# A change to a kernel

A Trainium2 kernel in Tile. Each change is traced through the code before it is run; then its result is given, and at the end why.

## The inputs

From the reference program:

~~~python
D_MODEL = 1024
BATCH = 1
SEQ = 256
DEPTH = 1
PLE_DIM = 256
CHUNK = 128
A_GROUPS = 8
A_GROUP_DIM = D_MODEL // A_GROUPS
A_WIDTH = A_GROUPS * A_GROUP_DIM
B_HEADS = 8
B_QK_DIM = 64
B_V_DIM = 2 * B_QK_DIM
B_QK_WIDTH = B_HEADS * 2 * B_QK_DIM
B_WIDTH = B_HEADS * B_V_DIM
Q_BLOCK = 128
ROPE_THETA = 10000.0
LN_EPS = 1e-5
RMS_EPS = 1e-5
DEEPNORM_ALPHA = (2 * DEPTH) ** 0.25
DEEPNORM_BETA = (8 * DEPTH) ** -0.25
IN_SIZES = (A_WIDTH, A_WIDTH, A_WIDTH, B_QK_WIDTH, B_QK_WIDTH, B_WIDTH, B_WIDTH, D_MODEL, D_MODEL)
IN_WIDTH = sum(IN_SIZES)
IN_OFFSETS = tuple(int(o) for o in np.cumsum(IN_SIZES)[:-1])
B_V_OFFSET = 3 * A_WIDTH + 2 * B_QK_WIDTH
MLA_HEADS = 8
MLA_Q_LORA = 256
MLA_KV_LORA = 128
MLA_NOPE = 64
MLA_ROPE = 32
MLA_V = 64
MLA_QK = MLA_NOPE + MLA_ROPE
MLA_WIDTH = MLA_HEADS * MLA_V
FOX_HEADS = 8
FOX_HEAD_DIM = 64
FOX_WIDTH = FOX_HEADS * FOX_HEAD_DIM
IN_COLS = MLA_Q_LORA + MLA_KV_LORA + MLA_ROPE + 3 * FOX_WIDTH + FOX_HEADS + 2 * D_MODEL
def setup_inputs(seed=0):
    out = dict(first_inputs(seed))
    for name, value in second_inputs(seed + 1).items():
        if name != "x":
            out[name + "_2"] = value
    return out
def setup_inputs(seed=0):
    import zlib
    import numpy as np
    out = dict(_drawn_inputs(seed))
    spreads = {}
    factors = {'a_ln_g': 5.131,
     'a_ln_b': 5.83,
     'a_b_s': 2.785,
     'b_lam_k1': 8.0,
     'b_lam_q2': 8.0,
     'b_subln_g': 6.486,
     'g_mix_norm_2': 3.579,
     'g_q_lat_2': 8.0,
     'g_kv_lat_2': 6.692,
     'g_final_2': 7.84,
     'g_ffn_norm_2': 2.908}
    for name, (base, spread) in spreads.items():
        noise = np.random.default_rng([zlib.crc32(name.encode()), seed]).standard_normal(out[name].shape)
        drawn = base * np.exp(spread * noise) if base else spread * noise
        out[name] = __import__('jax').numpy.asarray(drawn.astype(out[name].dtype))
    for name, factor in factors.items():
        out[name] = (out[name] * factor).astype(out[name].dtype)
    return out
~~~

## The kernel

This version passes the check below. Parts that the changes do not touch are left out, as marked.

~~~python
import math
from collections import deque
from contextlib import ExitStack
import numpy as np
import concourse.bass as bass
import concourse.tile as tile
from concourse import mybir
from concourse._compat import with_exitstack
F32 = mybir.dt.float32
F32R = mybir.dt.float32r
BF16 = mybir.dt.bfloat16
I32 = mybir.dt.int32
AF = mybir.ActivationFunctionType
OP = mybir.AluOpType
AX = mybir.AxisListType
PSUM = bass.MemoryType.PSUM
P = 128
D = 1024
KT = 8
NEG = -1.0e30
ALPHA = 2.0 ** 0.25
LAM_INIT = 0.8 - 0.6
NSLOT = 22
FINE = 6
NE = 64
FIXED = 6
HEAVY = 32
# ... lines 28 to 30 left out
def dram(ap, offset, dims):
    return bass.AP(tensor=ap.tensor, offset=ap.offset + offset, ap=dims)
MOD_AT = {12, 13, 15, 17, 20, 22, 25, 27, 30, 31, 34, 37, 40, 42, 45, 47, 49, 64, 66, 68, 70, 72, 74, 76}
class Lazy:
    def __init__(self, b, *what):
        self.b, self.what, self.t, self.pending = b, what, None, False
    def get(self):
        assert not self.pending, self.what
        if self.t is None:
# ... lines 40 to 43 left out
class Slab:
    def __init__(self, pieces, kts, cols, uses):
        self.pieces, self.kts, self.cols, self.uses = pieces, kts, cols, uses
        self.raw = self.hi = self.lo = None
        self.split = 0
class Builder:
    def __init__(self, ctx, tc):
        self.tc, self.nc = tc, tc.nc
        self.slot_pool = ctx.enter_context(tc.tile_pool(name="slots", bufs=1))
        self.keep = ctx.enter_context(tc.tile_pool(name="keep", bufs=1))
        self.work_ctx = ctx.enter_context(ExitStack())
        self.early = self.work_ctx.enter_context(tc.tile_pool(name="early", bufs=1))
        self.work = self.work_ctx.enter_context(tc.tile_pool(name="work", bufs=2))
        self.psum = ctx.enter_context(tc.tile_pool(name="psum", bufs=1, space=PSUM))
        self.acc_banks, self.aux_banks = deque([0, 1, 2]), deque([3, 4, 5, 6, 7])
        self.free_slots = deque(range(NSLOT))
        self.held = {}
        self.uid = 0
        self.loads = deque()
        self.reserve = 0
        self.late_reserve = 3
        self.waiting, self.max_waiting = 0, 5
# ... lines 66 to 72 stand in the diff
        self.smalls = deque()
        self.extras, self.hold, self.quiet, self.beats = deque(), False, False, 0
        self.extra = deque()
        self.ordered = False
    def name(self, s):
        self.uid += 1
        return f"{s}_{self.uid}"
    def slot(self, shape, dtype, name):
        n = self.free_slots.popleft()
        pool = self.slot_pool if n < NSLOT else self.work
        t = pool.tile(shape, dtype, tag=f"slot{n}", name=self.name(name), bufs=1)
        self.held[id(t)] = (n, t)
# ... lines 85 to 87 left out
    def free(self, *tiles):
        for t in tiles:
            t = t.get() if isinstance(t, Lazy) else t
            n, _ = self.held.pop(id(t))
            self.free_slots.append(n)
# ... lines 93 to 96 left out
    def tmp(self, shape, dtype, tag):
# ... lines 98 to 100 left out
        kind, bufs = ("tiny", 12) if size <= 16 else ("small", 6) if size <= 64 else ("medium", 3) if size <= 128 else ("large", 4) if size <= 512 else ("huge", 2)
        if self.fixed:
            kind, bufs = tag, self.fixed.get(tag, 2)
        return self.work.tile(shape, dtype, tag=kind, name=self.name(tag), bufs=bufs)
    def next_work(self, fixed, more):
# ... lines 106 to 108 left out
        self.work = self.work_ctx.enter_context(self.tc.tile_pool(name="work2", bufs=2, reuse_waits="tile"))
    def _bank(self, n):
        return self.psum.tile([P, 512], F32, tag=f"bank{n}", name=self.name(f"bank{n}"))
    def bank(self):
        self.aux_banks.rotate(-1)
        return self._bank(self.aux_banks[-1])
# ... lines 115 to 131 left out
    def add_slab(self, slab):
        first = self.n_slabs < FINE
        between = self.between if self.n_slabs == 0 else {}
        def load():
            slab.raw = self.slot([P, slab.kts, slab.cols], F32, "raw")
            slab.at = self.beats
            self.waiting += 1
            for src, c0, c1 in slab.pieces:
                if first:
                    for k in range(slab.kts):
                        self.nc.sync.dma_start(slab.raw[:, k, c0:c1], src[:, k])
                        if k in between:
                            between[k]()
                else:
                    self.nc.sync.dma_start(slab.raw[:, :, c0:c1], src)
        self.loads.append((load, False))
        for k in range(slab.kts):
            self.pieces.append((slab, k))
# ... lines 150 to 155 left out
    def piece(self, force=False):
        slab, k = self.pieces[0]
        nc = self.nc
        if slab.raw is None or not force and self.beats - slab.at < 4:
            return False
        if k == 0:
            if self.pairs >= self.max_pairs or len(self.free_slots) < 2:
                return False
            self.pairs += 1
            if slab.kts * slab.cols <= D:
                slab.tiles = [self.slot([P, 2, slab.kts, slab.cols], F32R, "hi_lo")]
                slab.hi, slab.lo = slab.tiles[0][:, 0], slab.tiles[0][:, 1]
            else:
# ... lines 169 to 176 stand in the diff
            self.waiting -= 1
        self.pieces.popleft()
        return True
    def need(self, slab):
        while slab.split < slab.kts:
            self.pump()
            while not self.piece(True):
                assert self.pairs < self.max_pairs and self.free_slots and self.loads, f"no room to split a weight slab: {self.pairs} {len(self.free_slots)} {[t.name for _, t in self.held.values()]}"
                self.pump(force=True)
    def unit(self, slab, t, act, k0, kt_all, outs, done=None, lo_last=False):
        nc = self.nc
        self.need(slab)
        steps = [(k, o, a, w) for k in range(slab.kts) for o in range(len(outs)) for a, w in ((0, slab.hi), (0, slab.lo), (1, slab.hi))]
        if lo_last == "w":
            steps.sort(key=lambda step: step[3] is slab.lo)
        elif lo_last:
            steps.sort(key=lambda step: step[2])
        left = [3 * slab.kts] * len(outs)
        for i, (k, o, a, w) in enumerate(steps):
            ps, c0, n = outs[o]
            left[o] -= 1
            stop = k0 + slab.kts == kt_all and left[o] == 0
            if t is None:
                nc.tensor.matmul(ps, w[:, k, c0:c0 + n], act[a][:, k0 + k], start=(k0 == 0 and i == 0), stop=stop, skip_group_check=True)
            else:
                nc.tensor.matmul(ps, act[a][:, k0 + k, t * P:(t + 1) * P], w[:, k, c0:c0 + n],
                                 start=(k0 == 0 and left[o] == 3 * slab.kts - 1), stop=stop)
            if (i + 1) % (3 * len(outs)) == 0:
                if done and i + 1 == len(steps):
                    done()
                self.beat()
        slab.uses -= 1
        if slab.uses == 0:
            self.free(*slab.tiles)
            self.pairs -= 1
    def beat(self):
# ... lines 213 to 216 left out
        for s in ready[:2]:
            n = next(s[0], StopIteration)
            self.streams.remove(s)
            if n is not StopIteration:
# ... lines 221 to 230 left out
    def banks(self, n_acc):
        self.acc_banks, self.aux_banks = deque(range(n_acc)), deque(range(n_acc, 8))
# ... lines 233 to 240 left out
    def finish(self, gen):
        self.streams = [s for s in self.streams if s[0] is not gen]
# ... lines 243 to 249 left out
                if 0 <= i - s < n:
                    stage(items[i - s])
                yield gap
    def rsqrt(self, out, in_, mul, eps):
        nc = self.nc
# ... lines 255 to 261 stand in the diff
            ps = self.bank()
            for j in range(n):
                f = k_src + k + j
                c = src[:, f::kts] if contiguous else src[:, f * P:(f + 1) * P]
                nc.tensor.transpose(ps[:, j * P:(j + 1) * P], c, self.ident)
# ... lines 267 to 274 stand in the diff
        for k in range(0, kts, 4):
            n = min(4, kts - k)
            ps = self.bank()
            for j in range(n):
                nc.tensor.transpose(ps[:, j * P:(j + 1) * P], src[:, k + j::kts], self.ident)
            val = self.tmp([P, n, P], F32, "val")
            h = hi[:, k:k + n, t * P:(t + 1) * P]
            l = lo[:, k:k + n, t * P:(t + 1) * P]
            for on_act in (True, False):
                for j in range(n):
                    i = ps[:, j * P:(j + 1) * P]
                    sc = scale[:, k + j:k + j + 1]
                    if shift is None and on_act:
                        nc.scalar.activation(h[:, j], i, AF.Copy, scale=sc)
                    elif shift is None:
                        nc.vector.tensor_scalar(val[:, j], i, sc, None, op0=OP.mult)
                    elif on_act:
                        nc.scalar.activation(h[:, j], i, AF.Identity, scale=sc, bias=shift[:, k + j:k + j + 1])
                    else:
                        nc.vector.tensor_scalar(val[:, j], i, sc, shift[:, k + j:k + j + 1], op0=OP.mult, op1=OP.add)
            nc.vector.tensor_tensor(l, val, h.bitcast(F32), op=OP.subtract)
            yield
@with_exitstack
def tile_block(ctx: ExitStack, tc: tile.TileContext, a: dict, out: bass.AP, taps=None):
    nc = tc.nc
    b = Builder(ctx, tc)
    ctx.enter_context(tc.manual_schedule())
# ... lines 302 to 305 left out
    ones = b.const([P, P], F32, "ones")
    nc.gpsimd.memset(ones, 1.0)
    b.ident = ident = b.const([P, P], F32, "ident")
    nc.gpsimd.affine_select(ident, ones, pattern=[[-1, P]], compare_op=OP.is_equal, fill=0.0, base=0, channel_multiplier=1)
# ... lines 310 to 317 left out
    x_sb = b.slot([P, 2, D], F32, "x")
    x_in = a["x"][0].rearrange("(t p) d -> p t d", p=P)
    def load_x(t, c, n=1):
        cc = slice(c * 512, (c + n) * 512)
        nc.sync.dma_start(x_sb[:, t, cc], x_in[:, t, cc])
    load_x(0, 0)
    b.between = {1: lambda: load_x(1, 0), 3: lambda: (load_x(0, 1), load_x(1, 1))}
    warm = b.bank()
    def warm_up(n):
        for _ in range(n):
            nc.tensor.matmul(warm[:, :P], ones, ident, start=True, stop=True, skip_group_check=True)
    warm_up(5)
    shelf = b.slot([P, 2, D], F32, "shelf")
    gate_m = shelf[:, 0]
    gate_f = b.const([P, D], F32, "gate_f")
    def room(lo, hi, tile=gate_f, **dims):
        v = tile[:, lo:hi]
        return v.rearrange(f"p ({' '.join(dims)} x) -> p {' '.join(dims)} x", **dims) if dims else v
    smalls = []
    def small(shape, dtype, name, *srcs, slow=False, keep=False, at=None):
        t = at if at is not None else (b.const if keep else b.dense)(shape, dtype, name)
        for i, src in enumerate(srcs):
            dst = t if len(srcs) == 1 else t[:, i]
            smalls.append((lambda dst=dst, src=src: nc.sync.dma_start(dst, src, **({"allow_slow_non_contiguous": True} if slow else {}))))
        return t
    def by_feature(name, lo, n):
        return a[name][0, lo:lo + n].rearrange("(p k) -> p k", p=P)
    pos_i = small([P, 2], I32, "pos_i", a["positions"][0].rearrange("(t p) -> p t", p=P), slow=True)
    c_col = small([P, KT], F32, "c_col", by_feature("c_2", 0, D))
# ... lines 347 to 353 stand in the diff
    b_f = small([P, 8], F32, "b_f", dram(a["b_forget_2"], 0, [[0, P], [1, 8]]))
    g_ffn = small([P, KT], F32, "g_ffn", by_feature("g_ffn_norm_2", 0, D))
    b_r = small([P, NE], F32, "b_r", dram(a["b_router_2"], 0, [[0, P], [1, NE]]), at=room(896, 960, shelf[:, 1]))
    freq = b.dense([P, 32], F32, "freq")
    for i in range(32):
# ... lines 359 to 361 left out
    cos_t, sin_t = room(512, 640, a=2), room(640, 768, a=2)
    def tables(pos, fr, cosv, sinv):
# ... lines 364 to 377 left out
        nc.scalar.activation(s_h, ang, AF.Sin, scale=0.5)
        nc.scalar.activation(c_h, mag, AF.Sin, bias=half_pi, scale=-0.5)
# ... lines 380 to 385 left out
    cos_2, sin_2 = room(768, 832, shelf[:, 1], t=2), room(832, 896, shelf[:, 1], t=2)
    w_in = a["w_in"][0]
    plan = {}
    def plan_slab(key, pieces, kts, cols, uses=2):
        slab = Slab(pieces, kts, cols, uses)
        plan.setdefault(key, []).append(slab)
        b.add_slab(slab)
    def plan_load(shape, name, parts, late=False):
        t = b.lazy(shape, F32, name)
        t.pending = True
        def load():
            t.pending = False
            for dst, src in parts:
                nc.sync.dma_start(dst(t.get()), src)
        b.loads.append((load, late))
        return t
    def plan_rows(name, srcs):
        return plan_load([P, 2, D], name, [(lambda t, i=i: t[:, i], dram(src, off, [[0, P], [1, D]])) for i, (src, off) in enumerate(srcs)])
    def rows(w, kt_all, contiguous):
        return w.rearrange("(p k) n -> p k n" if contiguous else "(k p) n -> p k n", p=P)
    def plan_gemm(keys, w, c0s, cols, kt_all, contiguous=False):
        v = rows(w, kt_all, contiguous)
        for keyset in keys:
            for k in range(0, kt_all, 4):
                n = min(4, kt_all - k)
                for key in keyset:
                    c0 = c0s[key]
# ... lines 413 to 438 stand in the diff
    def mod_ready(blk):
        while len(mod_streams) <= blk:
            b.run_extra()
        for m in mod_streams[:blk + 1]:
            b.finish(m)
    def mod_slab(blk, k):
        box = {}
        def load():
            box["raw"] = b.slot([P, 2 * D], F32, "wm")
            box["at"] = b.beats
            b.waiting += 1
            nc.sync.dma_start(box["raw"], w_mod[:, k, blk * 2 * D:(blk + 1) * 2 * D])
        def step(j, force=False):
            if "raw" not in box or not force and b.beats - box["at"] < 10:
                return False
            if k == 0 and j == 0:
                if not b.free_slots:
                    return False
                mod_acc[blk] = b.slot([P, 2 * D], F32, "mod_acc")
            d = mod_acc[blk][:, j * 512:(j + 1) * 512]
            r = box["raw"][:, j * 512:(j + 1) * 512]
            if k == 0:
                nc.vector.tensor_scalar(d, r, c_col[:, 0:1], None, op0=OP.mult)
            else:
                nc.vector.scalar_tensor_tensor(d, r, c_col[:, k:k + 1], d, op0=OP.mult, op1=OP.add)
            if j == 3:
                b.free(box["raw"])
                b.waiting -= 1
                if k == KT - 1:
                    mod_streams.append(b.stream(mod_finish(blk)))
# ... lines 469 to 475 left out
    b.extra = deque(mod_slab(blk, k) for blk in range(3) for k in range(KT))
    bs = room(0, D, g=8)
    cs = {}
    for key, c0 in (("q", 3072), ("k", 4096), ("v", 5120), ("za", 2048), ("zb", 6144), ("ga", 7168), ("gb", 8192), ("va", 1024), ("ua", 0)):
# ... lines 480 to 483 left out
        if key == "ua":
            b.loads.append((lambda: nc.sync.dma_start(bs, dram(a["a_b_s"], 0, [[0, P], [P, 8], [1, P]])), False))
# ... lines 486 to 495 left out
    w2v = rows(a["w_in_2"][0], KT, True)
    for k in (0, 4):
        plan_slab(("lat", 0), [(w2v[:, k:k + 4, 0:416], 0, 416), (w2v[:, k:k + 4, 1952:1960], 416, 424)], 4, 424)
    for key, c0 in (("fq", 416), ("fk", 928), ("fv", 1440), ("qup", None), ("Gb", 2984), ("Ga", 1960)):
        if key == "qup":
            plan_slab("qup", [(rows(a["w_q_up_2"][0], 2, True), 0, 768)], 2, 768)
            plan_slab("kvup", [(rows(a["w_kv_up_2"][0], 1, True), 0, 1024)], 1, 1024)
# ... lines 503 to 511 left out
    w_r = room(0, KT * NE, shelf[:, 1], k=KT)
    b.loads.append((lambda: nc.sync.dma_start(w_r, rows(a["w_router_2"][0], KT, True)), False))
    cs["w2", 0], cs["w2", 1] = 0, 512
    plan_gemm([[("w2", 0), ("w2", 1)]], a["w_out_2"][0], cs, 512, KT)
    sh_w = [plan_load([P, KT, 256], n, [(lambda t: t, rows(a[f"w_sh_{n}_2"][0], KT, True))]) for n in ("gate", "up")]
# ... lines 517 to 520 left out
    groups, at = [], {"H": 0, "L": HEAVY}
    for kind in GROUPS:
        n, cap = (2, 64) if kind == "H" else (4, 32)
        groups.append([(at[kind], n, cap), (at[kind] + n, n, cap)])
        at[kind] += 2 * n
    assert at == {"H": HEAVY, "L": NE}
    steps = [step for g in groups for step in g]
    places = {}
    def plan_step(step, what, halves=1):
        r0, n_e, _ = step
        n = (D if what == "d" else KT) // halves
        def load(j, i):
# ... lines 533 to 535 left out
            src = {"g": w_eg, "u": w_eu, "d": w_ed}[what]
            if r < FIXED:
                src = src[r]
            else:
# ... lines 540 to 542 left out
                src = src[bass.ds(places[r], 1)].rearrange("o p k n -> (o p) k n")
            t = experts[r, what]
            part = (slice(None), slice(None), slice(j * n, (j + 1) * n)) if what == "d" else (slice(None), slice(j * n, (j + 1) * n))
            nc.sync.dma_start(t[part], src[part])
# ... lines 547 to 549 left out
    for u, step in enumerate(steps):
        if u == SH_AT - 2:
            y_sh = b.lazy([P, 2, 512], F32, "y_sh")
            b.loads.append((y_sh.get, True))
            sh_d = plan_load([P, 2, D], "down", [(lambda t: t, rows(a["w_sh_down_2"][0], 2, True))], True)
# ... lines 555 to 559 left out
    class Gemm:
        def __init__(self, key, cols, kt_all, act, post, by_feature=False):
            self.by_feature = by_feature
# ... lines 563 to 565 left out
        def unit(self, i, t, lo_last=False):
            if self.ps[t] is None:
                self.ps[t] = b.acc_bank()
            ps = self.ps[t][:, :self.cols]
            last = i == len(self.slabs) - 1
            outs = [(ps, 0, self.cols)]
            if self.by_feature:
                outs = [(ps[:, 2 * P * j:2 * P * (j + 1)], P * (2 * t + j), P) for j in range(2)]
            b.unit(self.slabs[i], None if self.by_feature else t, self.act, 4 * i, self.kt_all, outs, (lambda: self.post(t, ps)) if last else None, lo_last)
        def run(self, tiles=(0, 1), lo_last=False):
            for i in range(len(self.slabs)):
                for t in tiles:
                    self.unit(i, t, lo_last if i == 0 else False)
    def slot_r(name, kts=KT):
        return b.lazy([P, kts, 2 * P], F32R, name)
    xT = (slot_r("xTh"), slot_r("xTl"))
    q_sb = b.lazy([P, 2, D], F32, "q")
    k_sb = b.lazy([P, 2, D], F32, "k")
    def rope_post(dst, c):
        def post(t, ps):
            v = ps.rearrange("p (h d) -> p h d", d=64)
            m1 = b.tmp([P, 8, 64], F32, "m1")
            m2 = b.tmp([P, 8, 64], F32, "m2")
# ... lines 589 to 595 stand in the diff
    def raw_post(dst, c):
        def post(j, ps):
            nc.scalar.copy(features(dst, c, j), ps)
        return post
    def copy_post(dst, c):
        def post(t, ps):
            nc.scalar.copy(dst[:, t, c * 512:(c + 1) * 512], ps)
# ... lines 603 to 607 left out
    for _ in b.split_T(x_sb[:, 0], 0, *xT, 4):
        pass
    warm_up(3)
    def rest_of_x():
        yield from b.split_T(x_sb[:, 1], 1, *xT, 4)
        yield 1
        yield from b.split_T(x_sb[:, 0], 0, *xT, 4, 4, 4)
        yield 1
        yield from b.split_T(x_sb[:, 1], 1, *xT, 4, 4, 4)
    b.stream(rest_of_x(), 1)
    def early():
        tables(pos_i, freq, cos_t, sin_t)
# ... lines 620 to 626 stand in the diff
    wsT = gate_m.rearrange("p (g n) -> p g n", g=8)
    def prep_ws():
        ws_m = b.slot([P, 8, P], F32, "ws_m")
        nc.gpsimd.affine_select(ws_m, ws_raw.get(), pattern=[[0, 8], [-1, P]], compare_op=OP.is_ge, fill=0.0, base=0, channel_multiplier=1)
        b.free(ws_raw)
        yield 10
        for j in range(2):
            ps = b.bank()
            for g in range(4):
                nc.tensor.transpose(ps[:, g * P:(g + 1) * P], ws_m[:, 4 * j + g], ident)
            nc.scalar.copy(wsT[:, 4 * j:4 * j + 4], ps.rearrange("p (g s) -> p g s", g=4))
            yield
        b.free(ws_m)
# ... lines 640 to 642 left out
    def prep_p():
        for t in range(2):
            yield from b.split_T(p_sb[:, t], t, *pT, 2)
        b.free(p_sb)
    neg_lam = b.dense([P, 1], F32, "neg_lam")
    def prep_lam():
# ... lines 649 to 653 left out
        nc.vector.tensor_tensor(neg_lam, sm[:, 1:2], sm[:, 0:1], op=OP.subtract)
        nc.vector.tensor_scalar(neg_lam, neg_lam, -LAM_INIT, None, op0=OP.add)
# ... lines 656 to 659 left out
    za = b.lazy([P, 2 * D], F32, "za")
    gza = [Gemm(("za", c), 512, KT, xT, raw_post(za, c), True) for c in range(2)]
    for i, g in enumerate(gq + gk):
# ... lines 663 to 666 left out
        g.run(lo_last="w" if i == 0 else False)
    qT = b.lazy([P, 8, 2 * P], F32, "qT")
    kT = b.lazy([P, 8, 2 * P], F32, "kT")
    def head_T(src, dst, scale):
        for t in range(2):
            for j in range(2):
                ps = b.bank()
                for h in range(4):
                    c = (4 * j + h) * P
                    nc.tensor.transpose(ps[:, h * P:(h + 1) * P], src[:, t, c:c + P], ident)
                nc.scalar.mul(dst[:, 4 * j:4 * j + 4, t * P:(t + 1) * P], ps.rearrange("p (h n) -> p h n", h=4), scale)
                yield
        b.free(src)
    def prep_qk():
        yield from head_T(q_sb, qT, 0.125)
        yield from head_T(k_sb, kT, 1.0)
    s_qk = b.stream(prep_qk())
    for g in gv:
        g.run()
    b.finish(s_qk)
    b.finish(s_lam)
    o_sb = b.lazy([P, 2, D], F32, "o")
    ssq = b.dense([P, 2, 8], F32, "ssq")
    dh = {}
    def diff_scores(h):
        sc = [b.bank(), b.bank()]
# ... lines 693 to 717 left out
    def diff_T(h):
        mixd, rec = dh[h]
        ps = b.bank()
# ... lines 721 to 723 left out
        nc.scalar.copy(aT, ps[:, :384])
        dh[h] = aT, rec
    def diff_out(h):
        aT, rec = dh.pop(h)
        ps = b.bank()
# ... lines 729 to 732 left out
        for t in range(2):
            oh = o_sb[:, t, h * P:(h + 1) * P]
# ... lines 735 to 737 left out
    def attention1():
        yield from b.skewed(range(8), (diff_scores, diff_T, diff_out), 3)
        b.free(qT, kT, gv_sb)
    s_att = b.stream(attention1())
    zb = b.lazy([P, 2, D], F32, "zb")
    gzb = [Gemm(("zb", c), 512, KT, xT, copy_post(zb, c)) for c in range(2)]
    for g in gza:
        g.run()
    def sig_post(dst, c):
        def post(t, ps):
            nc.scalar.activation(dst[:, t, c * 512:(c + 1) * 512], ps, AF.Sigmoid)
        return post
    def gate_post(dst, c):
        def post(j, ps):
            nc.scalar.activation(features(dst, c, j), ps, AF.Sigmoid)
# ... lines 753 to 756 left out
    gga = [Gemm(("ga", c), 512, KT, xT, gate_post(sga, c), True) for c in range(2)]
    for g in gzb:
        g.run()
    def silu(z):
        for t in range(2):
            for j in range(2):
# ... lines 763 to 769 stand in the diff
    b.finish(s_att)
    s_zb = b.stream(silu(zb))
    ggb[0].run()
    b.finish(s_zb)
    s_za = b.stream(silu(za))
    rs_o = b.dense([P, 2, 8], F32, "rs_o")
    ybT = (slot_r("ybTh"), slot_r("ybTl"))
# ... lines 777 to 787 stand in the diff
            yield
            nc.vector.tensor_tensor(o_sb[:, t], o_sb[:, t], zb[:, t], op=OP.mult)
# ... lines 790 to 796 stand in the diff
    va = b.lazy([P, 2, D], F32, "va")
    va_st = b.dense([P, 2, 2, 6], F32, "va_st")
    def va_post(c):
        def post(t, ps):
            d = va[:, t, c * 512:(c + 1) * 512]
# ... lines 802 to 804 left out
    gva = [Gemm(("va", c), 512, KT, xT, va_post(c)) for c in range(2)]
    ggb[1].run()
    b.finish(s_za)
    ua = b.lazy([P, 2 * D], F32, "ua")
    def ua_post(c):
# ... lines 810 to 816 stand in the diff
        g.run()
    def layer_norm(t, src, st, gain, bias_ap, out_ap, eps):
        mv = b.tmp([P, 2], F32, "mv")
        nc.vector.bn_aggr(mv, st)
        rs = b.tmp([P, 1], F32, "ln_rs")
        b.rsqrt(rs, mv[:, 1:2], 1.0, eps)
        yield 1
        for c in range(2):
            cc = slice(c * 512, (c + 1) * 512)
            nc.vector.scalar_tensor_tensor(src[:, cc], src[:, cc], mv[:, 0:1], gain[:, cc], op0=OP.subtract, op1=OP.mult)
            nc.vector.scalar_tensor_tensor(out_ap[:, cc], src[:, cc], rs, bias_ap[:, cc], op0=OP.mult, op1=OP.add)
        yield 2
    def ln_va():
        for t in range(2):
            yield from layer_norm(t, va[:, t], va_st[:, t], lnp[:, 0], lnp[:, 1], va[:, t], 1e-5)
        b.free(lnp)
    s_lnva = b.stream(ln_va())
    def split_into(dst, c, j, val):
        f = slice(4 * c + 2 * j, 4 * c + 2 * j + 2)
        v = val.rearrange("p (k n) -> p k n", k=2)
        nc.scalar.copy(dst[0][:, f], v)
        nc.vector.tensor_tensor(dst[1][:, f], v, dst[0][:, f].bitcast(F32), op=OP.subtract)
    def branch_b_post(c):
        def post(j, ps):
            d = features(sgb, c, j)
            nc.vector.tensor_tensor(d, ps, d, op=OP.mult)
        return post
    gbb = [Gemm(("bb", c), 512, KT, ybT, branch_b_post(c), True) for c in range(2)]
    for g in gua:
        g.run()
# ... lines 847 to 849 left out
    def gating():
        for j in range(4):
            ps = b.bank()
# ... lines 853 to 856 left out
            d = features(ua, j // 2, j % 2)
            m = b.tmp([P, 512], F32, "gm")
            nc.vector.tensor_tensor(m.rearrange("p (g t n) -> p g t n", g=2, t=2), ps.rearrange("p (g t n) -> p g t n", g=2, t=2),
                                    bs[:, 2 * j:2 * j + 2, None, :].to_broadcast([P, 2, 2, P]), op=OP.add)
# ... lines 861 to 863 left out
        b.free(va, ua, za)
    s_ya = b.stream(gating())
    mT = (slot_r("mTh"), slot_r("mTl"))
    def branch_a_post(c):
        def post(j, ps):
            d = features(sga, c, j)
            nc.vector.tensor_tensor(d, ps, d, op=OP.mult)
            nc.vector.tensor_tensor(d, d, features(sgb, c, j), op=OP.add)
# ... lines 872 to 874 left out
    for g in gbb:
        g.run()
    b.finish(s_ya)
    b.free(*ybT)
    for dst, m in ((gate_m, 2), (gate_f, 5)):
        nc.sync.dma_start(dst, dram(a["b_mod_2"], m * D, [[0, P], [1, D]]))
    base = b.lazy([P, 2, D], F32, "base")
    gpg = [Gemm(("pg", c), 512, KT, xT, sig_post(base, c)) for c in range(2)]
    gba[0].run()
    gba[1].run()
    b.free(*yaT)
    def ple_post(c):
        def post(t, ps):
            d = base[:, t, c * 512:(c + 1) * 512]
            nc.vector.tensor_tensor(d, ps, d, op=OP.mult)
            nc.vector.scalar_tensor_tensor(d, x_sb[:, t, c * 512:(c + 1) * 512], ALPHA, d, op0=OP.mult, op1=OP.add)
# ... lines 891 to 896 left out
            nc.vector.bn_stats(x1_st[:, t, c], d)
        return post
    gmx = [Gemm(("mx", c), 512, KT, mT, mix_post(c)) for c in range(2)]
    for g in gpg:
        g.run()
# ... lines 902 to 910 stand in the diff
    mod_ready(0)
    nc.vector.scalar_tensor_tensor(scale_m, mod_col[:, 1], 1.0, g_mix, op0=OP.add, op1=OP.mult)
    def rms_scale(t, src, dst):
        ss = b.tmp([P, 2], F32, "ss")
        for c in range(2):
            cc = slice(c * 512, (c + 1) * 512)
            nc.scalar.activation(dst[:, cc], src[:, cc], AF.Square, accum_out=ss[:, c:c + 1])
# ... lines 918 to 920 left out
        nc.vector.tensor_scalar(dst, src, rs, None, op0=OP.mult)
    xn = b.lazy([P, 2, D], F32, "xn")
    def enter2(t):
        yield from layer_norm(t, x1[:, t], x1_st[:, t], lnx[:, 0], lnx[:, 1], x1[:, t], 1e-5)
# ... lines 925 to 927 left out
        yield 1
        yield from b.scaled_T(xn[:, t], t, *hT, KT, scale_m, mod_col[:, 0])
        b.quiet = False
    b.max_pairs = 6
    for i, c, t in ((0, 0, 0), (0, 0, 1), (0, 1, 0), (1, 0, 0), (1, 1, 0)):
# ... lines 933 to 941 stand in the diff
    lat, fq = lat_fq[:, :, :424], lat_fq[:, :, 424:].rearrange("p t (h d) -> p t h d", d=66)
    fk = b.lazy([P, 2, 8, 66], F32, "fk")
    vv = b.lazy([P, 2, 2, 512], F32, "vv")
    for tl, col, val in ((fq, 65, 1.0), (fk, 64, 1.0)):
        nc.gpsimd.memset(tl[:, :, :, col:col + 1], val)
    def lat_post(t, ps):
        nc.scalar.copy(lat[:, t], ps)
    def head_post(dst):
        def post(t, ps):
            nc.scalar.copy(dst[:, t, :, 0:64], ps.rearrange("p (h d) -> p h d", d=64))
        return post
    def fv_post(t, ps):
        nc.scalar.copy(vv[:, 1, t], ps)
    g_lat = Gemm(("lat", 0), 424, KT, hT, lat_post)
    g_fq = Gemm(("fq", 0), 512, KT, hT, head_post(fq))
    g_fk = Gemm(("fk", 0), 512, KT, hT, head_post(fk))
# ... lines 958 to 963 stand in the diff
    b.free(xn, lnx)
    g_lat.run((1,), True)
    latT = b.lazy([P, 2, 3, 2 * P], F32R, "latT")
    k_mla = b.lazy([P, 2, 8, 96], F32, "k_mla")
    q_mla = b.lazy([P, 2, 8, 96], F32, "q_mla")
    upper = room(512, 640, shelf[:, 1])
    nc.gpsimd.affine_select(upper, ones, pattern=[[1, P]], compare_op=OP.is_ge, fill=0.0, base=0, channel_multiplier=-1)
    logf = b.dense([P, 2, 8], F32, "logf")
    def rope_small(dst, src, t, n):
        m1 = b.tmp([P, n, 32], F32, "r1")
        m2 = b.tmp([P, n, 32], F32, "r2")
        nc.vector.tensor_tensor(m1, src, cos_2[:, t, None, :].to_broadcast([P, n, 32]), op=OP.mult)
        nc.vector.tensor_tensor(m2[:, :, :16], src[:, :, 16:], sin_2[:, t, None, :16].to_broadcast([P, n, 16]), op=OP.mult)
        nc.vector.tensor_tensor(m2[:, :, 16:], src[:, :, :16], sin_2[:, t, None, 16:].to_broadcast([P, n, 16]), op=OP.mult)
        nc.vector.tensor_tensor(dst, m1, m2, op=OP.add)
    def latents():
# ... lines 980 to 993 left out
        for t in range(2):
            kp = b.tmp([P, 1, 32], F32, "kpe")
            rope_small(kp, lat[:, t, None, 384:416], t, 1)
            nc.gpsimd.tensor_copy(k_mla[:, t, :, 64:96], kp.to_broadcast([P, 8, 32]))
        yield 3
        for t in range(2):
            yield from b.scaled_T(lat[:, t, :256], t, latT[:, 0, 0:2], latT[:, 1, 0:2], 2, g_ql)
            yield from b.scaled_T(lat[:, t, 256:384], t, latT[:, 0, 2:3], latT[:, 1, 2:3], 1, g_kvl)
    def forget():
# ... lines 1003 to 1013 left out
        ps = b.bank()
        nc.tensor.matmul(ps[:, 0:8], upper, logf[:, 0], start=True, stop=True)
        nc.tensor.matmul(ps[:, 8:16], upper, logf[:, 1], start=True, stop=False)
        nc.tensor.matmul(ps[:, 8:16], ones, logf[:, 0], start=False, stop=True)
        for t in range(2):
            v = ps[:, 8 * t:8 * t + 8]
            nc.vector.tensor_scalar(fq[:, t, :, 64], v, 8.0, None, op0=OP.mult)
            nc.vector.tensor_scalar(fk[:, t, :, 65], v, -8.0, None, op0=OP.mult)
        yield
    def lat_chain():
        yield from latents()
        yield from forget()
# ... lines 1026 to 1032 stand in the diff
        d = q_mla[:, t, 4 * half:4 * half + 4]
        nc.scalar.copy(d[:, :, :64], v[:, :, :64])
        rope_small(d[:, :, 64:], v[:, :, 64:], t, 4)
    def kv_up_post(t, half, ps):
        v = ps.rearrange("p (h d) -> p h d", d=128)
        nc.scalar.copy(k_mla[:, t, 4 * half:4 * half + 4, :64], v[:, :, :64])
        nc.vector.tensor_copy(vv[:, 0, t, 256 * half:256 * half + 256].rearrange("p (h d) -> p h d", d=64), v[:, :, 64:])
# ... lines 1040 to 1044 left out
    def heads_T(src, width, dst, scale):
        for t in range(2):
            for j in range(2):
                ps = b.bank()
                for h in range(4):
                    nc.tensor.transpose(ps[:width, h * P:(h + 1) * P], src[:, t, 4 * j + h], ident)
                nc.scalar.mul(dst[:width, 4 * j:4 * j + 4, t * P:(t + 1) * P], ps[:width].rearrange("p (h n) -> p h n", h=4), scale)
                yield 1
    def soft_heads(qT, kT, width, v, which):
        st = {}
        def scores(h):
            sc = b.bank()
# ... lines 1057 to 1073 left out
        def transposed(h):
            pr = st[h]
            ps = b.bank()
# ... lines 1077 to 1080 left out
        def weighted(h):
            if h % 2 == 0:
                return
            ps = b.bank()
# ... lines 1085 to 1088 left out
            hi, lo = (p[:, h // 2] for p in o_T(which))
            nc.scalar.copy(hi, ps[:, :2 * P])
            nc.vector.tensor_tensor(lo, ps[:, :2 * P], hi.bitcast(F32), op=OP.subtract)
        return b.skewed(range(8), (scores, transposed, weighted), 1)
    def attention2(q_src, k_src, width, v, scale, which):
        qT = b.lazy([P, 8, 2 * P], F32, "qT2")
        kT = b.lazy([P, 8, 2 * P], F32, "kT2")
        yield from heads_T(q_src, width, qT, scale)
        b.free(lat_fq if which == "of" else q_src)
        yield from heads_T(k_src, width, kT, 1.0)
        b.free(k_src)
        yield from soft_heads(qT, kT, width, v, which)
        b.free(qT, kT)
    ready = []
    def attention_all():
# ... lines 1104 to 1110 stand in the diff
    Gb = b.lazy([P, 2 * D], F32, "Gb")
    g_gates = [Gemm((key, c), 512, KT, hT, raw_post(dst, c), True) for key, dst in (("Gb", Gb), ("Ga", Ga)) for c in range(2)]
    for i, (key, k0, cols, kts, post) in enumerate((("qup", 0, 384, 2, q_up_post), ("kvup", 2, 512, 1, kv_up_post))):
        act = (latT[:, 0, k0:k0 + kts], latT[:, 1, k0:k0 + kts])
        for t in range(2):
            pss = [b.bank() for _ in range(2)]
            b.unit(plan[key][0], t, act, 0, kts, [(pss[c][:, :cols], cols * c, cols) for c in range(2)])
            for c in range(2):
                post(t, c, pss[c][:, :cols])
            g_gates[0].unit(i, t)
    b.free(latT)
    ready.append(True)
    b.max_pairs = 3
    for g in g_gates[1:]:
        g.run()
    b.free(*hT)
# ... lines 1127 to 1130 left out
    def of_post(c):
        def post(j, ps):
            d = features(Gb, c, j)
            nc.vector.tensor_tensor(d, ps, d, op=OP.mult)
        return post
    def om_post(c):
        def post(j, ps):
            d = features(Ga, c, j)
            nc.vector.tensor_tensor(d, ps, d, op=OP.mult)
            nc.vector.tensor_tensor(d, d, features(Gb, c, j), op=OP.add)
            split_into(m2T, c, j, d)
# ... lines 1142 to 1148 stand in the diff
    b.finish(s_at)
    b.free(vv)
    gates2(Ga)
    Gemm(("om", 0), 512, 4, o_T("om"), om_post(0), True).run()
    Gemm(("om", 1), 512, 4, o_T("om"), om_post(1), True).run()
    b.free(oT["om"])
    b.late_reserve = 1
    b.free(Ga, Gb)
    mod_ready(2)
    x2 = x1
    def mix2_post(c):
        def post(t, ps):
            d = x2[:, t, c * 512:(c + 1) * 512]
            s = b.tmp([P, 512], F32, "gm")
            nc.vector.tensor_tensor(s, ps, gate_m[:, c * 512:(c + 1) * 512], op=OP.mult)
# ... lines 1164 to 1174 left out
    sh = [shelf[:, 0, :256], None]
    score = room(640, 768, shelf[:, 1], t=2)
    def h2_T(t):
        for k in range(0, KT, 4):
            ps = b.bank()
            for j in range(4):
                nc.tensor.transpose(ps[:, j * P:(j + 1) * P], xh[:, t, k + j::KT], ident)
            for j in range(4):
# ... lines 1183 to 1186 left out
                else:
                    nc.scalar.activation(o, i, AF.Identity, scale=sc, bias=bi)
    def router(t):
        ps = b.bank()
# ... lines 1191 to 1193 left out
    def shared_hidden(t, ks=range(KT), ps=None):
        ps = b._bank(2 * t) if ps is None else ps
# ... lines 1196 to 1206 left out
    nc.gpsimd.affine_select(strict16, ones, pattern=[[1, P]], compare_op=OP.is_gt, fill=0.0, base=0, channel_multiplier=-1)
# ... lines 1208 to 1211 left out
    tie_row, tie_col, eid_col = (room(lo, hi, shelf[:, 1]) for lo, hi in ((768, 832), (832, 833), (833, 834)))
# ... lines 1213 to 1223 left out
    def route(t):
# ... lines 1225 to 1242 left out
        nc.vector.tensor_tensor(mc[:, :NE].rearrange("p (g e) -> p g e", e=8), ch.rearrange("p (g e) -> p g e", e=8),
                                left[:, :8, None].to_broadcast([P, 8, 8]), op=OP.add)
# ... lines 1245 to 1259 left out
        ps = b.bank()
# ... lines 1261 to 1265 left out
    def split_xh(t):
        x_t = xh[:, t].rearrange("p (f k) -> p f k", k=KT)
        hi, lo = (v[:, t].rearrange("p k f -> p f k") for v in (xh_hi, xh_lo))
        nc.scalar.copy(hi, x_t)
        nc.gpsimd.tensor_tensor(lo, x_t, hi.bitcast(F32), op=OP.subtract)
    b.banks(4)
    for i, c, t in ((0, 0, 0), (0, 0, 1), (0, 1, 0), (1, 0, 0), (1, 1, 0)):
        gw2[c].unit(i, t)
    rms_scale(0, x2[:, 0], xh[:, 0])
    for i, c in ((0, 1), (1, 0), (1, 1)):
        gw2[c].unit(i, 1)
    b.free(*m2T)
# ... lines 1278 to 1289 left out
    b.free(xh)
# ... lines 1291 to 1298 left out
    b.free(h2, *sh_w)
# ... lines 1300 to 1308 left out
    by_e = room(0, 512, shelf[:, 1])
    perm, key, cnt, less, more = (room(lo, lo + NE, shelf[:, 1]) for lo in (512, 576, 640, 704, 896))
    key_col, rank_col = (room(lo, lo + 1, shelf[:, 1])[:NE] for lo in (960, 961))
    most = room(962, 963, shelf[:, 1])
    def order():
        ps = b._bank(1)
# ... lines 1315 to 1320 left out
        nc.scalar.copy(cnt, ps[:, :NE])
        nc.vector.scalar_tensor_tensor(more[:NE], key[:NE], key_col, ones[:NE, :NE], op0=OP.is_gt, op1=OP.mult, accum_out=rank_col)
# ... lines 1323 to 1325 left out
        ps = b._bank(0)
# ... lines 1327 to 1329 left out
        nc.scalar.copy(by_e[:NE], ps[:NE])
        yield
        ps = b._bank(1)
# ... lines 1333 to 1337 left out
        nc.tensor.matmul(ps[:, 256:320], ones[:NE], less[:NE], start=True, stop=True, skip_group_check=True)
        gate_r, part = (room(lo, lo + 2 * NE, shelf[:, 1], t=2) for lo in (0, 128))
# ... lines 1340 to 1385 left out
    def gather(q):
# ... lines 1387 to 1394 left out
        for k in range(0, KT, 2):
# ... lines 1396 to 1403 left out
            for j in range(2):
                nc.scalar.activation(xg[q][:, k + j], ps[:, 256 * j:256 * j + 256], AF.Identity,
                                     scale=scale_f[:, k + j:k + j + 1], bias=shift_f[:, k + j:k + j + 1])
# ... lines 1407 to 1411 left out
        ps = b._bank((p + 1) % 2)
# ... lines 1413 to 1424 left out
        ps = b._bank(7)
# ... lines 1426 to 1431 left out
        ps = b._bank(7 if c else p % 2)
# ... lines 1433 to 1450 left out
        for i, part in enumerate(yhl[p, c]):
# ... lines 1452 to 1474 left out
        ps = b._bank(2)
# ... lines 1476 to 1492 left out
        ps = b._bank(p % 2)
# ... lines 1494 to 1563 left out
    with tc.If(count > 0):
        nc.vector.tensor_tensor(full, xh_hi.get().bitcast(F32), xh_lo.get().bitcast(F32), op=OP.add)
        for t in range(2):
            for k in range(KT):
                nc.tensor.transpose(bank_T[:, :P], full[:, t, k], ident)
                nc.scalar.activation(h2f[:, k, t * P:(t + 1) * P], bank_T[:, :P], AF.Identity,
                                     scale=scale_f[:, k:k + 1], bias=shift_f[:, k:k + 1])
# ... lines 1571 to 1614 left out
~~~

## The check

Each version is built for the chip and then run in the instruction-level simulator with its race detector on. The run must end, and the outputs must be finite and agree with the reference within bounds. A version can fail by a data race, a semaphore race, a deadlock, NaN or inf, wrong values, a read of memory that it has not written, or a refusal by the build. The simulator fills memory that was never written with NaN and refuses most reads of bytes that still belong to an earlier tile. Tile gives a tile its slot at its first write; tiles of one tag take their slots in the order in which the code first writes them, while other ready work may be reordered; a deadlock over slots is found when the kernel is built.

## Change 1, to the kernel above

~~~diff
--- before.py
+++ after.py
@@ -66,7 +66,6 @@
         self.pieces = deque()
         self.pairs = 0
         self.max_pairs = 3
-        self.on_pool = (1, 3)
         self.streams = []
         self.n_slabs = 0
         self.fixed = None
@@ -169,8 +168,7 @@
                 slab.tiles = [self.slot([P, slab.kts, slab.cols], F32R, n) for n in ("hi", "lo")]
                 slab.hi, slab.lo = slab.tiles
         nc.scalar.copy(slab.hi[:, k], slab.raw[:, k])
-        eng = nc.gpsimd if k in self.on_pool else nc.vector
-        eng.tensor_tensor(slab.lo[:, k], slab.raw[:, k], slab.hi[:, k].bitcast(F32), op=OP.subtract)
+        nc.vector.tensor_tensor(slab.lo[:, k], slab.raw[:, k], slab.hi[:, k].bitcast(F32), op=OP.subtract)
         slab.split = k + 1
         if slab.split == slab.kts:
             self.free(slab.raw)
@@ -255,7 +253,7 @@
         t = self.tmp(list(out.shape), F32, f"rs{out.shape[1]}")
         nc.vector.tensor_scalar(t, in_, mul, eps, op0=OP.mult, op1=OP.add)
         nc.gpsimd.tensor_tensor(out, t, self.neg_half[:, :out.shape[1]], op=OP.pow)
-    def split_T(self, src, t, hi, lo, kts, k_base=0, k_src=0, contiguous=False):
+    def split_T(self, src, t, hi, lo, kts, k_base=0, k_src=0, contiguous=False, scale=None):
         nc = self.nc
         for k in range(0, kts, 4):
             n = min(4, kts - k)
@@ -267,8 +265,12 @@
             v = ps[:, :n * P].rearrange("p (k n) -> p k n", k=n)
             h = hi[:, k_base + k:k_base + k + n, t * P:(t + 1) * P]
             l = lo[:, k_base + k:k_base + k + n, t * P:(t + 1) * P]
-            nc.scalar.copy(h, v)
-            nc.vector.tensor_tensor(l, v, h.bitcast(F32), op=OP.subtract)
+            if scale is None:
+                nc.scalar.copy(h, v)
+                nc.vector.tensor_tensor(l, v, h.bitcast(F32), op=OP.subtract)
+            else:
+                nc.scalar.activation(h, v, AF.Copy, scale=scale)
+                nc.vector.scalar_tensor_tensor(l, v, scale, h.bitcast(F32), op0=OP.mult, op1=OP.subtract)
             yield
     def scaled_T(self, src, t, hi, lo, kts, scale, shift=None):
         nc = self.nc
@@ -347,7 +349,7 @@
     pos_i2 = small([P, 2], I32, "pos_i2", a["positions_2"][0].rearrange("(t p) -> p t", p=P), slow=True)
     lam_in = small([P, 4, 64], F32, "lam_in", *(dram(a[n], 0, [[0, P], [1, 64]]) for n in ("b_lam_q1", "b_lam_k1", "b_lam_q2", "b_lam_k2")), at=room(0, 256, a=4))
     mod_col = small([P, 4, KT], F32, "mod_col", *(by_feature("b_mod_2", m * D, D) for m in (0, 1, 3, 4)), keep=True)
-    sub_g = small([P, P], F32, "sub_g", dram(a["b_subln_g"], 0, [[0, P], [1, P]]), at=room(0, 128, shelf[:, 1]))
+    sub_g = small([P, 1], F32, "sub_g", by_feature("b_subln_g", 0, P))
     g_mix = small([P, KT], F32, "g_mix", by_feature("g_mix_norm_2", 0, D))
     g_ql = small([P, 2], F32, "g_ql", by_feature("g_q_lat_2", 0, 256))
     g_kvl = small([P, 1], F32, "g_kvl", by_feature("g_kv_lat_2", 0, P))
@@ -413,26 +415,37 @@
                     plan_slab(key, [(v[:, k:k + n, c0:c0 + cols], 0, cols)], n, cols)
     w_mod = rows(a["w_mod_2"][0], KT, True)
     mod_acc = [None] * 3
+    mod_dram = ctx.enter_context(tc.tile_pool(name="mod_dram", bufs=1, space=bass.MemoryType.DRAM))
     def mod_finish(blk):
         acc = mod_acc[blk]
+        yield 6
+        ps = b.bank()
+        for j in range(4):
+            nc.tensor.matmul(ps[32 * j:32 * j + 32], ones[:, :32], acc[:, j * 512:(j + 1) * 512], start=True, stop=True)
+        rows = acc[:, :512]
+        nc.scalar.copy(rows, ps)
+        line = mod_dram.tile([4, 512], F32, name=f"mod_line_{blk}", tag=f"mod_line_{blk}")
+        nc.scalar.dma_start(line, rows[0::32])
+        yield 8
+        flat = line.rearrange("a n -> (a n)")
+        for half in range(2):
+            part = 2 * blk + half
+            v = flat[half * D:(half + 1) * D]
+            if part in (2, 5):
+                all_g = acc[:, D:2 * D]
+                nc.scalar.dma_start(all_g, dram(v, 0, [[0, P], [1, D]]))
+            else:
+                col = acc[:, 512 + KT * half:512 + KT * (half + 1)]
+                nc.scalar.dma_start(col, v.rearrange("(p k) -> p k", p=P))
+        yield 8
         for half in range(2):
             part = 2 * blk + half
             if part in (2, 5):
-                for c in range(2):
-                    ps = b.bank()
-                    nc.tensor.matmul(ps, ones, acc[:, half * D + c * 512:half * D + (c + 1) * 512], start=True, stop=True)
-                    g = (gate_m if part == 2 else gate_f)[:, c * 512:(c + 1) * 512]
-                    nc.vector.tensor_tensor(g, ps, g, op=OP.add)
-                    yield
+                g = gate_m if part == 2 else gate_f
+                nc.vector.tensor_tensor(g, all_g, g, op=OP.add)
             else:
-                ps = b.bank()
-                v = acc[:, half * D:(half + 1) * D].rearrange("p (f k) -> p k f", k=KT)
-                for k in range(KT):
-                    nc.tensor.matmul(ps[:, k:k + 1], v[:, k], ones[:, 0:1], start=True, stop=True)
-                    if k % 4 == 3:
-                        yield
                 m = mod_col[:, {0: 0, 1: 1, 3: 2, 4: 3}[part]]
-                nc.vector.tensor_tensor(m, ps[:, :KT], m, op=OP.add)
+                nc.vector.tensor_tensor(m, acc[:, 512 + KT * half:512 + KT * (half + 1)], m, op=OP.add)
         b.free(acc)
         yield
     mod_streams = []
@@ -589,7 +602,7 @@
             nc.vector.tensor_tensor(m1, v, cos_t[:, t, None, :].to_broadcast([P, 8, 64]), op=OP.mult)
             nc.vector.tensor_tensor(m2[:, :, :32], v[:, :, 32:], sin_t[:, t, None, :32].to_broadcast([P, 8, 32]), op=OP.mult)
             nc.vector.tensor_tensor(m2[:, :, 32:], v[:, :, :32], sin_t[:, t, None, 32:].to_broadcast([P, 8, 32]), op=OP.mult)
-            nc.gpsimd.tensor_tensor(dst[:, t, c * 512:(c + 1) * 512].rearrange("p (h d) -> p h d", d=64), m1, m2, op=OP.add)
+            nc.vector.tensor_tensor(dst[:, t, c * 512:(c + 1) * 512].rearrange("p (h d) -> p h d", d=64), m1, m2, op=OP.add)
         return post
     def features(tile, c, j):
         return tile[:, 1024 * c + 512 * j:1024 * c + 512 * (j + 1)]
@@ -620,7 +633,7 @@
         yield 14
         c_sig = b.tmp([P, KT], F32, "c_sig")
         nc.scalar.activation(c_sig, c_col, AF.Sigmoid)
-        nc.vector.tensor_tensor(c_col, c_col, c_sig, op=OP.mult)
+        nc.gpsimd.tensor_tensor(c_col, c_col, c_sig, op=OP.mult)
         yield 25
         tables(pos_i2, freq[:, 0:32:2], cos_2, sin_2)
     b.stream(early(), 10)
@@ -763,7 +776,7 @@
                 s = b.tmp([P, 512], F32, "sg")
                 zc = features(z, t, j) if z is za else z[:, t, j * 512:(j + 1) * 512]
                 nc.scalar.activation(s, zc, AF.Sigmoid)
-                nc.gpsimd.tensor_tensor(zc, zc, s, op=OP.mult)
+                nc.vector.tensor_tensor(zc, zc, s, op=OP.mult)
                 yield 6
     for g in gga:
         g.run()
@@ -777,11 +790,8 @@
     def gate_b():
         rf = rs_o.rearrange("p t h -> p (t h)")
         b.rsqrt(rf, ssq.rearrange("p t h -> p (t h)"), 1.0 / P, 1e-5)
-        for t in range(2):
-            zv = zb[:, t].rearrange("p (h d) -> p h d", d=P)
-            nc.gpsimd.tensor_tensor(zv, zv, sub_g[:, None, :].to_broadcast([P, 8, P]), op=OP.mult)
-            yield 2
-        nc.vector.tensor_scalar(rf, rf, 1.0 - LAM_INIT, None, op0=OP.mult)
+        nc.gpsimd.tensor_scalar(sub_g, sub_g, 1.0 - LAM_INIT, None, op0=OP.mult)
+        yield 5
         for t in range(2):
             ov = o_sb[:, t].rearrange("p (h d) -> p h d", d=P)
             nc.vector.tensor_tensor(ov, ov, rs_o[:, t, :, None].to_broadcast([P, 8, P]), op=OP.mult)
@@ -790,7 +800,7 @@
             yield
         for t in range(2):
             yield 2
-            yield from b.split_T(o_sb[:, t], t, *ybT, KT)
+            yield from b.split_T(o_sb[:, t], t, *ybT, KT, scale=sub_g)
         tap("yb", o_sb)
         b.free(o_sb, zb)
     s_gb = b.stream(gate_b())
@@ -810,7 +820,7 @@
         def post(j, ps):
             d = features(ua, c, j)
             nc.scalar.activation(d, ps, AF.Gelu)
-            nc.gpsimd.tensor_tensor(d, d, features(za, c, j), op=OP.mult)
+            nc.vector.tensor_tensor(d, d, features(za, c, j), op=OP.mult)
         return post
     gua = [Gemm(("ua", c), 512, KT, xT, ua_post(c), True) for c in range(2)]
     for g in gva:
@@ -902,9 +912,9 @@
     b.free(*xT)
     b.free(sga, sgb)
     gpl = [Gemm(("pl", c), 512, 2, pT, ple_post(c)) for c in range(2)]
+    b.banks(4)
     for g in gpl:
-        g.run()
-    b.free(x_sb)
+        g.unit(0, 0)
     x1 = base
     hT = (slot_r("hTh"), slot_r("hTl"))
     scale_m = b.dense([P, KT], F32, "scale_m")
@@ -933,9 +943,13 @@
         gmx[c].unit(i, t)
     s_e0 = b.stream(enter2(0))
     b.hold = True
+    for g in gpl:
+        g.unit(0, 1)
     for i, c in ((0, 1), (1, 0), (1, 1)):
         gmx[c].unit(i, 1)
+    b.free(x_sb)
     b.free(*mT)
+    b.banks(3)
     b.finish(s_e0)
     s_e1 = b.stream(enter2(1))
     lat_fq = b.slot([P, 2, 952], F32, "lat_fq")
@@ -958,6 +972,7 @@
     g_fv = Gemm(("fv", 0), 512, KT, hT, fv_post)
     g_lat.run((0,), True)
     g_fq.run((0,))
+    g_fk.run((0,))
     b.finish(s_e1)
     b.hold = False
     tap("x1", x1)
@@ -1026,7 +1041,7 @@
     s_lat = b.stream(lat_chain())
     g_fq.run((1,))
     b.max_pairs = 4
-    g_fk.run()
+    g_fk.run((1,))
     b.finish(s_lat)
     def q_up_post(t, half, ps):
         v = ps.rearrange("p (h d) -> p h d", d=96)
@@ -1104,7 +1119,6 @@
         yield from attention2(fq, fk, 66, vv[:, 1], 0.125, "of")
         assert ready
         yield from attention2(q_mla, k_mla, 96, vv[:, 0], 1.0 / math.sqrt(96.0), "om")
-    b.on_pool = (0, 1, 2, 3)
     s_at = b.stream(attention_all())
     g_fv.run()
     Ga = b.lazy([P, 2 * D], F32, "Ga")
@@ -1142,7 +1156,6 @@
         return post
     m2T = (slot_r("m2Th"), slot_r("m2Tl"))
     gates2(Gb)
-    b.on_pool = (1, 3)
     for c in range(2):
         Gemm(("of", c), 512, 4, o_T("of"), of_post(c), True).run()
     b.free(oT["of"])
~~~

### Trace

1. Hunks, in order.
 - `on_pool` goes and every low-half subtract in `piece` runs on VectorE.
 - `split_T` gains `scale`.
 - `sub_g` becomes a [P, 1] column in `b.dense`.
 - `mod_finish` now goes through four 32-row matmuls, a DRAM line and DMAs back into `acc`.
 - `rope_post`, `silu` and `ua_post` move to VectorE; the `c_col` multiply moves to GpSimd.
 - `gate_b` scales `sub_g`, not `zb`.
 - `gpl` is split into t=0 before and t=1 inside the `gmx` sequence, with `b.banks(4)` and later `b.banks(3)`; `x_sb` is freed later.
 - `g_fk` is split into (0,) and (1,).
 - Both later `on_pool` settings go.

2. Is any `on_pool` reader left? The attribute is removed in `__init__`, `piece`, before `s_at` and after `gates2(Gb)`. No printed line still names it. The subtract operands are SBUF slots, legal for VectorE.

3. Does `sub_g` index the right feature? The default `contiguous=False` gives `c = src[:, f * P:(f + 1) * P]`, so chunk f is head f and the transposed partition is d in 0..127. `by_feature("b_subln_g", 0, P)` puts element d on partition d. The factor 0.8 moves from `rf` to `sub_g`, applied once, before `split_T`. h = v·scale and l = v·scale − h, so h + l is the scaled value. `scalar_tensor_tensor` takes one PSUM tensor, `v`, with `h` in SBUF, within the one-PSUM-input limit that the Trainium skill's PSUM page gives. `AF.Copy` with a column scale already appears in `scaled_T`. The arithmetic agrees.

4. `mod_finish`, matmuls. For j=0..3 the output is `ps[32j:32j+32]`, 512 columns, from `ones[:, :32]` and `acc[:, 512j:512j+512]`. All have `start=True` in one bank. Could one clear another's bits? The PSUM page says the cleared region is the bank times the quadrants written; each j owns one quadrant, and nothing accumulates afterwards. All 128 rows are written before `nc.scalar.copy(rows, ps)`. That copy overwrites acc columns 0..511 after matmul j=0 read them, an overlap within one tile, which Tile orders.

5. `mod_finish`, round trip. `rows[0::32]` selects partitions 0, 32, 64, 96, so line row j holds columns 512j.. and `flat[n]` is column n. Blk 0: cols 512:520 and 520:528 receive parts 0 and 1. Blk 1: half 0 is part 2, `all_g` = acc[1024:2048]; half 1 is part 3, cols 520:528. Blk 2: part 4 in 512:520, part 5 in `all_g`. No destinations overlap, and `(p k)` matches `mod_col`. `all_g` is set in the same blk that uses it. The line is a tile written by one DMA and read by later ones; the hand-built `dram(v, ...)` keeps `v.tensor` and `v.offset`. Whether tracking follows that AP is not printed; the handle is at least the same one. `gate_m` and `gate_f` are added to no earlier than before, and `mod_ready(2)` still exhausts the streams before `mix2_post`.

6. Engine moves. `m1`, `m2`, `zc`, `s`, `ua`, `za`, `c_col` and `c_sig` are SBUF tiles, so either engine may touch them, and Tile re-derives the waits.

7. `gpl` data order. `ple_post` for t=1 completes `base[:, 1]` before the three t=1 `gmx` units, whose i=1 units call `mix_post`. `enter2(0)` reads only row block 0. `x_sb` is freed after the last `ple_post`. Values are in order.

8. `gpl` banks. `b.banks(4)` sets `acc_banks` to 0,1,2,3. `Gemm.unit` takes a bank when `self.ps[t] is None` and never gives one back. The body of `acc_bank` is left out. `bank()` next to it rotates its deque, and no printed call returns a bank, so turn-taking is the reading that fits. Takes by hand:
 - gpl[0] t0: bank 0, finished at once.
 - gpl[1] t0: bank 1, finished.
 - gmx[0] t0 at (0,0,0): bank 2.
 - gmx[0] t1 at (0,0,1): bank 3, only i=0 done.
 - gmx[1] t0 at (0,1,0): bank 0.
 - (1,0,0) and (1,1,0) finish banks 2 and 0 without a new take.
 - gpl[0] t1: bank 1. gpl[1] t1: bank 2.
 - gmx[1] t1 at (0,1): bank 3 again.

9. Is bank 3 free by then? The last loop is `for i, c in ((0, 1), (1, 0), (1, 1))`. The unit that finishes gmx[0] t1 is (1, 0), after (0, 1). At (0, 1), gmx[0].ps[1] in bank 3 still holds a half sum, awaiting its i=1 matmuls and the `mix_post` read. Before the change three banks served: c0t0 = n, c0t1 = n+1, c1t0 = n+2, c1t1 = n+3, which is c0t0's finished bank. The two gpl takes put c1t1 four places after c0t1, exactly one turn of four banks.

10. What follows? Each bank tag has one buffer, the pool having `bufs=1`. The new `bank3` tile's first matmul needs the slot of the old tile. The old tile is released only after its (1, 0) matmuls and `mix_post`. Those matmuls come later on TensorE in the written order, under `tc.manual_schedule()`. So the first waits for the later and the later stands behind the first: a cycle, found when the kernel is built. `b.banks(3)` comes after these units and changes nothing.

11. `g_fk.run((0,))`: lat 2, fq 2 and fk 2 slabs make 6 pairs, equal to `max_pairs = 6`; the sixth is taken at 5, so the pair test is met. The slot total depends on unprinted lazy tiles and cannot be formed.

12. Weighing. The scale fold, mod path and engine moves hold on the printed lines. The bank 3 reuse is met on every run through the written order; only an unseen `acc_bank` that skips open banks, or the scheduler lifting the (1, 0) matmuls ahead, would avoid it. Slot pressure from the later frees is only possible. The forecast is a slot deadlock over the tag `bank3` at build.

Verdict before the run: it deadlocks (chance of passing: 14 in 100).

### Result

The version deadlocked.

~~~text
DeadlockException: Deadlock detected!
Tile raw_486_3858 (needed by I-3859, InstDMACopy from kernel.py::145) is waiting for a slot of tag 'slot11' of pool 'slots' (bufs=1); all of that tag's slots are held by lo_444_3551.
Tile bank3_460_3655 (needed by I-3656, InstMatmult from kernel.py::200) is waiting for a slot of tag 'bank3' of pool 'psum' (bufs=1); all of that tag's slots are held by bank3_438_3520.
Tile lat_fq_471_3746 (needed by I-3747, InstMemset from kernel.py::960) is waiting for a slot of tag 'slot15' of pool 'slots' (bufs=1); all of that tag's slots are held by raw_445_3572.
If the tiles on a line above must be live at the same time, raise bufs= for their tag or give some of them another tag.
  line 1624, in kernel: with tile.TileContext(nc) as tc:
~~~

## Trying a fix

Steps 9 and 10 found it: bank3_460 is gmx[1] t=1, whose first matmul I-3656 waits on bank3_438, the open gmx[0] t=1. The slot11 and slot15 lines likely follow from the stall. A repair can finish gmx[0] t=1 first; no other printed sequence repeats this.

~~~diff
--- before.py
+++ after.py
@@ -946,5 +946,5 @@
     for g in gpl:
         g.unit(0, 1)
-    for i, c in ((0, 1), (1, 0), (1, 1)):
+    for i, c in ((1, 0), (0, 1), (1, 1)):
         gmx[c].unit(i, 1)
     b.free(x_sb)
~~~

Unit (1, 0) now completes bank 3 and its `mix_post` before (0, 1) takes that bank again, so the wait points backwards in the written order. All four gmx slabs were split by the t=0 units, and each reordered unit frees one pair, so the pair counts stay equal. The risks are a separate slot cycle behind the slot11 or slot15 line and an untested DRAM round trip in `mod_finish`; both look smaller than the fault closed. Chance of passing: 82 in 100.

The patched version passed the check.

The pass confirms that closing `gmx[0]` t=1 before `gmx[1]` t=1 opens removes the deadlock, and the `slot11` and `slot15` waits went with it. It tests no other hunk alone, and the patched version was not run on a chip. The patch cures the fault and keeps every hunk of the change. The first matmul of unit (0, 1) now waits for the `mix_post` of unit (1, 0), written before it, to read the same bank.

## Why change 1 failed

The deciding rule is that a bank tag has one slot, released only after the last use of its tile, so under `tc.manual_schedule()` a group that is still open must be finished in written order before its bank is taken again. It comes from `bufs=1` and `tc.manual_schedule()` in the code and from the message. Before the change both `gpl` tiles ran ahead of `gmx`, so with three banks the fourth `gmx` take met the bank that `gmx[0]` t=0 had finished with.

On a chip. The build stops while the instructions are being ordered, so no program exists and nothing reaches a chip.

The trace in hindsight. The forecast was right, and steps 8 to 10 decided it.

Step 8 rested on the left-out body of `acc_bank`, read as taking turns. The named tag `bank3` and the pass of the patched version, which changes only the order of the last `gmx` units, support that reading. The message also settles the doubt in step 12 about skipping open banks or lifting the (1, 0) matmuls. Step 11 left the slot total open, and step 5 left tracking through `dram(v, ...)` open; the patched version keeps both and passes the simulator. No second fault showed.

To carry over. When work that takes rotating PSUM banks is moved or added while accumulation groups are open, list every take in written order and check that the last use of each reused bank's old tile, its reads included, is written before the reuse.
